# A change to a kernel

A Trainium2 kernel in Tile. Each change is traced through the code before it is run; then its result is given, and at the end why.

## The inputs

From the reference program:

~~~python
D_MODEL = 1024
BATCH = 1
SEQ = 512
DEPTH = 2
N_MIXERS = 2
N_GLA = (DEPTH + 1) // 2
N_MLA = DEPTH // 2
EPS = 1e-6
GLA_HEADS = 4
GLA_DK = D_MODEL // 2 // GLA_HEADS
GLA_DV = D_MODEL // GLA_HEADS
GLA_GATE_RANK = 16
GLA_TAU = 16.0
GLA_CHUNK = 64
MLA_HEADS = 8
MLA_NOPE = 128
MLA_ROPE = 64
MLA_VDIM = 128
MLA_Q_RANK = 384
MLA_KV_RANK = 256
ROPE_THETA = 10000.0
Q_BLOCK = 128
D_FF = -(-8 * D_MODEL // (3 * 256)) * 256
DEPTH_2 = 1
POOL_WIDTH = D_MODEL // 2
POOL_GROUPS = 4
POOL_GROUP_WIDTH = POOL_WIDTH // POOL_GROUPS
POOL_WINDOWS = (2, 4, 8, 16)
CONV_WIDTH = D_MODEL // 2
CONV_KERNEL = 31
N_BRANCHES = 2
IN_WIDTH = POOL_WIDTH + 2 * CONV_WIDTH + N_BRANCHES * D_MODEL
PEER_HEADS = 8
PEER_KEY_DIM = 256
PEER_HALF_DIM = PEER_KEY_DIM // 2
N_KEYS = 128
N_EXPERTS = N_KEYS * N_KEYS
PEER_TOPK_HALF = 16
PEER_TOPK = 16
PEER_CHUNK = 128
N_MOD = 6
_drawn_inputs = setup_inputs
def setup_inputs(seed=0):
    out = dict(first_inputs(seed))
    for name, value in second_inputs(seed + 1).items():
        if name != "x":
            out[name + "_2"] = value
    return out
def setup_inputs(seed=0):
    import zlib
    import numpy as np
    out = dict(_drawn_inputs(seed))
    spreads = {}
    factors = {'norm_mix': 2.87,
     'norm_ffn': 2.754,
     'gla_g_out': 4.477,
     'mla_g_q': 8.0,
     'mla_g_kv': 8.0,
     'final_norm': 2.723,
     'ada_b_2': 5.742,
     'norm1_g_2': 4.989,
     'b_in_2': 34.98,
     'pool_scale_2': 6.468,
     'dw_bias_2': 64.0,
     'conv_ln_g_2': 46.677,
     'conv_ln_b_2': 64.0,
     'norm2_g_2': 19.119}
    for name, (base, spread) in spreads.items():
        noise = np.random.default_rng([zlib.crc32(name.encode()), seed]).standard_normal(out[name].shape)
        drawn = base * np.exp(spread * noise) if base else spread * noise
        out[name] = __import__('jax').numpy.asarray(drawn.astype(out[name].dtype))
    for name, factor in factors.items():
        out[name] = (out[name] * factor).astype(out[name].dtype)
    return out
~~~

## The kernel

This version passes the check below. Parts that the changes do not touch are left out, as marked.

~~~python
from contextlib import ExitStack
import numpy as np
import concourse.bass as bass
import concourse.tile as tile
from concourse import mybir
from concourse._compat import with_exitstack
F32 = mybir.dt.float32
# ... lines 8 to 13 stand in the diff
DRAM = bass.MemoryType.DRAM
P = 128
S = 512
D = 1024
KD = 8
NT = 4
# ... lines 20 to 22 left out
UB = 16
GLA_H = 4
MLA_H = 8
LEVELS = (64, 32, 16, 8, 4, 2, 1)
WINDOWS = (2, 4, 8, 16)
# ... lines 28 to 33 stand in the diff
    return np.arange(a, a + P)
def _blocks():
    seq = []
    def mat(name, layer, rows, cols):
        for k in range(rows):
            seq.append((name, layer, k, cols))
    glr = np.full(P, -1)
    glr[:16] = 3072 + np.arange(16)
    mat("gla_w_in", 0, KD, glr)
# ... lines 43 to 54 stand in the diff
        for half in range(2):
            for i in range(half * 11, half * 11 + 11):
                mat("ffn_w_in", layer, KD, _r(i * P))
                mat("ffn_w_in", layer, KD, _r(DFF + i * P))
            for n in range(8):
# ... lines 60 to 66 stand in the diff
    mat("mla_w_in", 0, KD, np.concatenate([e + 1, e, e + 1, e]))
    for h in range(MLA_H):
        mat("mla_w_kv_up", 0, 2, _r(h * 256))
    seq.extend([("pad",)] * ((-len(seq)) % 4))
    for half in range(2):
# ... lines 72 to 110 left out
VOFF = {}
_o = 0
for _n, _k in _VECS:
    VOFF[_n] = _o
    _o += _k
NV = _o
C_ID, C_IO, C_CM, C_PR, C_FR, C_SG = 0, 128, 256, 384, 448, 449
NC_ = 450
@with_exitstack
def block_kernel(ctx, tc, x_in, wst, vec, cst, gmask, smask, pos, ada1, ada2, wgate, keys, ust, vex, out):
    nc = tc.nc
    V, A_, T_, G_, SP = nc.vector, nc.scalar, nc.tensor, nc.gpsimd, nc.sync
    const = ctx.enter_context(tc.tile_pool(name="const", bufs=1))
    keep = ctx.enter_context(tc.tile_pool(name="keep", bufs=1))
# ... lines 125 to 130 stand in the diff
    vt = const.tile([P, NV], F32, name="vt")
    SP.dma_start(vt, vec)
    ct = const.tile([P, NC_], F32, name="ct")
    SP.dma_start(ct, cst)
    ident = ct[:, C_ID:C_ID + P]
# ... lines 136 to 138 left out
    def vc(name, i, n=1):
        return vt[:, VOFF[name] + i:VOFF[name] + i + n]
    x = [keep.tile([P, S], F32, name=f"x{k}") for k in range(KD)]
    hh = [keep.tile([P, S], F32R, name=f"hh{k}") for k in range(KD)]
    hl = [keep.tile([P, S], F32R, name=f"hl{k}") for k in range(KD)]
# ... lines 144 to 146 left out
    def split(hi, lo, src):
        A_.copy(hi, src)
        V.tensor_sub(lo, src, hi.bitcast(F32))
    def blk(name, n=1):
        while SEQ[state["i"]][0] == "pad":
            state["i"] += 1
        i = state["i"]
        assert SEQ[i][0] == name, (SEQ[i], name)
# ... lines 155 to 161 stand in the diff
            split(whi, wlo, raw)
            state["u"], state["hi"], state["lo"] = u, whi, wlo
        state["i"] = i + n
        s = slice(o * P, (o + n) * P)
        return state["hi"][:, s], state["lo"][:, s]
    def mm3(out_, wh, wl, ah, al, first, last):
        T_.matmul(out_, wh, ah, start=first, stop=False)
        T_.matmul(out_, wh, al, start=False, stop=False)
        T_.matmul(out_, wl, ah, start=False, stop=last)
    def proj(name, ah, al, tag="mm"):
        p = bank(tag)
        n = len(ah)
        for k in range(n):
            wh, wl = blk(name)
            mm3(p, wh, wl, ah[k], al[k], k == 0, k == n - 1)
        return p
    def silu_c(name, l):
        s = sm.tile([P, KD], F32, name=f"sc{l}", bufs=1)
        A_.activation(s, vc(name, 0, KD), AF.Silu)
# ... lines 181 to 200 stand in the diff
        V.scalar_tensor_tensor(o, sc_, 1.0, g, op0=ALU.add, op1=ALU.mult)
        return o
    def rsqrt(src, n, mul, tag):
        v = sm.tile([P, 16], F32, tag=f"rv{tag}", name="rv")[:, :n]
        i = sm.tile([P, 16], I32, tag=f"ri{tag}", name="ri")[:, :n]
        y = sm.tile([P, 16], F32, tag=f"ry{tag}", name="ry")[:, :n]
        t = sm.tile([P, 16], F32, tag=f"rt{tag}", name="rt")[:, :n]
        V.tensor_scalar(v, src, mul, EPS, op0=ALU.mult, op1=ALU.add)
        V.tensor_single_scalar(i, v.bitcast(I32), 1, op=ALU.logical_shift_right)
        V.tensor_scalar(y.bitcast(I32), i, -1.0, float(0x5f3759df), op0=ALU.mult, op1=ALU.add)
        V.tensor_scalar(v, v, -0.5, None, op0=ALU.mult)
        for _ in range(3):
            V.tensor_mul(t, y, y)
            V.tensor_mul(t, t, v)
            V.scalar_tensor_tensor(y, t, 1.5, y, op0=ALU.add, op1=ALU.mult)
        return y
    def colsums(p, col, sqs):
        for c in range(NT):
            for i, s in enumerate(sqs):
                T_.matmul(p[:, col + c:col + c + 1], s[:, c * P:(c + 1) * P], ones,
                          start=i == 0, stop=i == len(sqs) - 1)
    def bcast(y, col):
        p = bank("acc")
        for c in range(NT):
            T_.transpose(p[:, c * P:(c + 1) * P], y[:, col + c:col + c + 1].to_broadcast([P, P]), ident)
        return p
    class Sq:
        def __init__(self, pool, tag):
            self.pool, self.tag, self.n = pool, tag, 0
            self.acc = None
        def add(self, src, scale=None, last=False):
            s = self.pool.tile([P, S], F32, tag=f"sq{self.tag}", bufs=2, name="sq")
            kw = {} if scale is None else {"scale": scale}
            A_.activation(s, src, AF.Square, **kw)
            if self.acc is None:
                self.acc = s
                self.parts = [s]
            elif last:
                self.parts = [self.acc, s]
            else:
                if self.n == 1:
                    a = self.pool.tile([P, S], F32, tag=f"sa{self.tag}", bufs=1, name="sa")
                    V.tensor_add(a, self.acc, s)
                    self.acc = a
                else:
                    V.tensor_add(self.acc, self.acc, s)
                self.parts = [self.acc]
# ... lines 248 to 254 stand in the diff
                                   op0=ALU.add, op1=ALU.subtract)
    def norm_mod(sq, gain, shift):
        p = bank("acc")
        colsums(p, 0, sq.parts)
        modulated(bcast(rsqrt(p[:, :NT], NT, 1.0 / D, "n"), 0), gain, shift)
# ... lines 260 to 312 stand in the diff
                    s = slice(c * P, (c + 1) * P)
# ... lines 314 to 405 stand in the diff
                for i in range(11):
                    p = proj("ffn_w_in", hh, hl)
                    s = fp.tile([P, S], F32, tag="s", bufs=2, name="s")
                    A_.activation(s, p, AF.Silu)
                    p = proj("ffn_w_in", hh, hl)
                    V.tensor_mul(s, s, p)
                    a = fp.tile([P, S], F32R, name=f"fh{i}")
                    c = fp.tile([P, S], F32R, name=f"fl{i}")
# ... lines 414 to 432 stand in the diff
        SP.dma_start(posi, pos.to_broadcast([P, S]))
        ang = mp.tile([P, S], F32, tag="m1", name="ang")
        V.tensor_copy(ang, posi)
        V.tensor_scalar(ang, ang, ct[:, C_FR:C_FR + 1], None, op0=ALU.mult)
        cosT = mp.tile([P, S], F32, name="cosT")
        sinT = mp.tile([P, S], F32, name="sinT")
        MAGIC = 12582912.0
        tp = 2.0 * np.pi
        parts = []
        r_ = tp
        for _ in range(5):
# ... lines 444 to 449 left out
        V.tensor_scalar(tq, tq, MAGIC, 2048.0, op0=ALU.subtract, op1=ALU.mult)
# ... lines 451 to 454 left out
        V.tensor_scalar(tw, tw, MAGIC, None, op0=ALU.subtract)
        V.scalar_tensor_tensor(ang, tw, -parts[0], ang, op0=ALU.mult, op1=ALU.add)
        for i in range(1, 5):
            V.scalar_tensor_tensor(ang, tq, -parts[i], ang, op0=ALU.mult, op1=ALU.add)
            V.scalar_tensor_tensor(ang, tw, -parts[i], ang, op0=ALU.mult, op1=ALU.add)
        PI = 3.1415925
        V.tensor_scalar(ang, ang, PI, -PI, op0=ALU.min, op1=ALU.max)
        A_.activation(sinT, ang, AF.Sin)
        V.tensor_scalar(sinT, sinT, ct[:, C_SG:C_SG + 1], None, op0=ALU.mult)
        V.tensor_scalar(tw, ang, float(np.pi / 2), None, op0=ALU.add)
        V.tensor_scalar(tq, tw, float(np.pi), -tp, op0=ALU.is_gt, op1=ALU.mult)
# ... lines 466 to 505 stand in the diff
        vn = [mp.tile([P, 1024], F32, name=f"mv{c}") for c in range(NT)]
        for half in range(2):
            pv = [bank("acc") for _ in range(NT)]
            for k in range(2):
# ... lines 510 to 533 stand in the diff
                po = bank("acc")
                for qb in range(NT):
                    n = (qb + 1) * P
                    qs = slice(qb * P, (qb + 1) * P)
                    sc = bank("mm")
                    T_.matmul(sc[:, :n], qn[:, qs], kn[h][:, :n], start=True, stop=False)
                    T_.matmul(sc[:, :n], qr[rr, qs], kr[rr, :n], start=False, stop=True)
                    V.tensor_add(sc[:, qs], sc[:, qs], cm)
# ... lines 542 to 573 stand in the diff
        if n == KD - 1:
            p = bank("acc")
            colsums(p, 0, sq.parts)
            colsums(p, NT, sg.parts)
    r1 = rsqrt(p[:, :NT], NT, 1.0 / D, "n")
    m2 = sm.tile([P, NT], F32, name="m2", bufs=1)
# ... lines 580 to 585 stand in the diff
    modulated(bcast(r2, 0), gains(2, 0, vc("norm1_g_2", 0, KD)), mods[2][:, 0:KD])
    with tc.tile_pool(name="b2", bufs=1) as bp:
        PADC = TAPS - 1
        glu = []
        for n in range(4):
            p = proj("w_in_2", hh, hl)
            t = bp.tile([P, PADC + S], F32, name=f"glu{n}")
            V.memset(t[:, :PADC], 0.0)
            A_.activation(t[:, PADC:], p, AF.Identity, bias=vc("b_in_2", 4 + n))
            glu.append(t)
# ... lines 596 to 609 stand in the diff
            while sh < w:
                nx = bp.tile([P, 16 + S], F32, tag="pq", bufs=2, name="pq")
# ... lines 612 to 618 stand in the diff
            V.tensor_sub(mean[:, :16], e, pt[:, 16:32])
            a = bp.tile([P, S], F32R, name=f"ph{g}")
            c = bp.tile([P, S], F32R, name=f"pl{g}")
            split(a, c, mean)
            ph_.append(a)
            pl_.append(c)
        sg = []
        for n in range(16):
            p = proj("w_in_2", hh, hl)
# ... lines 628 to 647 stand in the diff
            p = proj("pool_up_2", ph_, pl_)
            V.tensor_mul(sg[n], sg[n], p)
        p = bank("acc")
        colsums(p, 0, yc)
# ... lines 652 to 658 stand in the diff
        p = bank("acc")
        colsums(p, 0, s3.parts)
# ... lines 661 to 667 stand in the diff
        for n in range(8):
            p = proj("conv_out_2", ph_, pl_)
# ... lines 670 to 681 stand in the diff
        IT = [pp.tile([P, S], F32, name=f"it{i}") for i in range(3)]
        gd = dr.tile([S // TS, P, P, TS], F32, name="gd")
        with tc.tile_pool(name="sel", bufs=1) as sp:
            VV = [sp.tile([P, PH, 2, 16], F32, name=f"vv{c}") for c in range(NT)]
            II = [sp.tile([P, PH, 2, 16], U32, name=f"ii{c}") for c in range(NT)]
            TOP = [sp.tile([P, PH, 16], F32, name=f"top{c}") for c in range(NT)]
            PO = [sp.tile([P, PH, 16], U32, name=f"po{c}") for c in range(NT)]
            for h in range(PH):
# ... lines 690 to 695 left out
                for c in range(NT):
# ... lines 697 to 700 left out
                    for half in range(2):
                        s = p[:, half * P:(half + 1) * P]
                        v_, i_ = VV[c][:, h, half, :], II[c][:, h, half, :]
# ... lines 704 to 720 left out
            for c in range(NT):
                cs = slice(c * P, (c + 1) * P)
# ... lines 723 to 752 left out
            for s in range(S // TS):
# ... lines 754 to 769 left out
                SP.dma_start(gd[s], sg_)
        with tc.tile_pool(name="exp", bufs=1) as ep:
            for g in range(P // GJ):
                Wh, Wl = [], []
                for j2 in range(g * GJ // 2, (g + 1) * GJ // 2):
# ... lines 775 to 781 stand in the diff
                    split(uh, ul, raw)
                    for jj in range(2):
                        p = bank("mm")
                        for k in range(KD):
                            o = (jj * KD + k) * P
                            mm3(p, uh[:, o:o + P], ul[:, o:o + P], hh[k], hl[k], k == 0, k == KD - 1)
# ... lines 788 to 791 left out
                        wh = ep.tile([P, S], F32R, tag="wh_", bufs=12, name="wh_")
                        wl = ep.tile([P, S], F32R, tag="wl_", bufs=12, name="wl_")
                        split(wh, wl, a)
                        Wh.append(wh)
                        Wl.append(wl)
# ... lines 797 to 803 stand in the diff
                        vh = wp.tile([P, 2048], F32R, tag="whi", name="whi")
                        vl = wp.tile([P, 2048], F32R, tag="wlo", name="wlo")
                        split(vh, vl, raw)
                        for j in range(4):
                            for dd in range(4):
                                o = j * 512 + dd * P
                                i = j4 * 4 + j
# ... lines 811 to 817 stand in the diff
    colsums(p, 0, sq.parts)
    rs = bcast(rsqrt(p[:, :NT], NT, 1.0 / D, "n"), 0)
    for k in range(KD):
        V.scalar_tensor_tensor(x[k], x[k], vc("final_g_2", k), rs, op0=ALU.mult, op1=ALU.mult)
        SP.dma_start(out[k * P:(k + 1) * P, :], x[k])
# ... lines 823 to 842 left out
def _constants():
    c = np.zeros((P, NC_), np.float32)
    i = np.arange(P)
    c[:, C_ID:C_ID + P] = np.eye(P)
    c[:, C_IO:C_IO + P] = i
    c[:, C_CM:C_CM + P] = np.where(i[None, :] <= i[:, None], 0.0, -1.0e30)
    for g, w in enumerate(WINDOWS):
# ... lines 850 to 856 stand in the diff
    gm[:, 7] = np.eye(P)
    sm = np.ones((P, S), np.float32)
    sm[:, ::P] = 0.0
    return c, gm, sm
def kernel(**inputs):
# ... lines 862 to 865 left out
    cst, gm, smk = _constants()
# ... lines 867 to 884 left out
    args = [nc.dram_tensor(k, v.shape, mybir.dt.from_np(v.dtype), kind="ExternalInput").ap()
            for k, v in arrays.items()]
    args.append(nc.dram_tensor("out_0_dram", (D, S), F32, kind="ExternalOutput").ap())
# ... lines 888 to 892 left out
~~~

## The check

Each version is built for the chip and then run in the instruction-level simulator with its race detector on. The run must end, and the outputs must be finite and agree with the reference within bounds. A version can fail by a data race, a semaphore race, a deadlock, NaN or inf, wrong values, a read of memory that it has not written, or a refusal by the build. The simulator fills memory that was never written with NaN and refuses most reads of bytes that still belong to an earlier tile. Tile gives a tile its slot at its first write; tiles of one tag take their slots in the order in which the code first writes them, while other ready work may be reordered; a deadlock over slots is found when the kernel is built.

## Change 1, to the kernel above

~~~diff
--- before.py
+++ after.py
@@ -8,6 +8,7 @@
 F32R = mybir.dt.float32r
 I32 = mybir.dt.int32
 U32 = mybir.dt.uint32
+U8 = mybir.dt.uint8
 AF = mybir.ActivationFunctionType
 ALU = mybir.AluOpType
 PSUM = bass.MemoryType.PSUM
@@ -28,6 +29,7 @@
 TAPS = 31
 PH = 8
 GJ = 8
+RAW = 3
 JG = 4
 TS = 32
 def _r(a):
@@ -43,12 +45,12 @@
     for h in range(GLA_H):
         mat("gla_w_in", 0, KD, _r(h * P))
         mat("gla_w_in", 0, KD, _r(512 + h * P))
-    for n in range(8):
-        mat("gla_w_in", 0, KD, _r(2048 + n * P))
     for half in range(2):
         for k in range(KD):
             for c in range(4):
                 seq.append(("gla_w_in", 0, k, _r(1024 + half * 512 + c * P)))
+        for n in range(4):
+            mat("gla_w_in", 0, KD, _r(2048 + (half * 4 + n) * P))
     for n in range(8):
         mat("gla_w_out", 0, KD, _r(n * P))
     def ffn(layer):
@@ -60,7 +62,7 @@
                 for k in range(half * 11, half * 11 + 11):
                     seq.append(("ffn_w_out", layer, k, _r(n * P)))
     ffn(0)
-    for n in range(5):
+    for n in (3, 4, 0, 1, 2):
         mat("mla_w_in", 0, KD, _r(n * P))
     e = 640 + 2 * np.arange(32)
     mat("mla_w_in", 0, KD, np.concatenate([e, e + 1, e, e + 1]))
@@ -125,6 +127,8 @@
     wp = ctx.enter_context(tc.tile_pool(name="wp", bufs=2))
     sm = ctx.enter_context(tc.tile_pool(name="sm", bufs=2))
     ps = ctx.enter_context(tc.tile_pool(name="ps", bufs=1, space=PSUM))
+    main = ExitStack()
+    mn = main.enter_context(tc.tile_pool(name="mn", bufs=1))
     dr = ctx.enter_context(tc.tile_pool(name="dr", bufs=1, space=DRAM))
     def bank(tag="mm"):
         return ps.tile([P, S], F32, tag=tag, bufs=4, name=tag)
@@ -155,7 +159,7 @@
         u, o = divmod(i, UB)
         assert o + n <= UB
         if state.get("u") != u:
-            raw = wp.tile([P, UB * P], F32, tag="raw", bufs=3, name="raw")
+            raw = wp.tile([P, UB * P], F32, tag="raw", bufs=RAW, name="raw")
             SP.dma_start(raw, wst[u])
             whi = wp.tile([P, UB * P], F32R, tag="whi", name="whi")
             wlo = wp.tile([P, UB * P], F32R, tag="wlo", name="wlo")
@@ -181,20 +185,28 @@
         return s
     def ada(l, w, sc, bias, pieces=range(6)):
         for p in pieces:
-            acc = wp.tile([P, D], F32, tag="acc", bufs=1, name="acc")
-            for k2 in range(KD // 2):
-                raw = wp.tile([P, 2, D], F32, tag="raw", bufs=3, name="raw")
-                SP.dma_start(raw, w[k2 * 2 * P:(k2 + 1) * 2 * P, p * D:(p + 1) * D].rearrange("(k p) n -> p k n", p=P))
-                for i in range(2):
-                    k = 2 * k2 + i
-                    if k == 0:
-                        V.tensor_scalar(acc, raw[:, i], sc[:, 0:1], None, op0=ALU.mult)
-                    else:
-                        V.scalar_tensor_tensor(acc, raw[:, i], sc[:, k:k + 1], acc, op0=ALU.mult, op1=ALU.add)
+            acc = mn.tile([P, D], F32, tag="acc", bufs=1, name="acc")
+            for k in range(KD):
+                raw = mn.tile([P, D], F32, tag="araw", bufs=2, name="araw")
+                SP.dma_start(raw, w[k * P:(k + 1) * P, p * D:(p + 1) * D])
+                if k == 0:
+                    V.tensor_scalar(acc, raw, sc[:, 0:1], None, op0=ALU.mult)
+                else:
+                    V.scalar_tensor_tensor(acc, raw, sc[:, k:k + 1], acc, op0=ALU.mult, op1=ALU.add)
+                if k < KD - 1:
+                    yield
             pm = bank("acc")
             for n in range(8):
                 T_.matmul(pm[:, n:n + 1], acc[:, n * P:(n + 1) * P], ones, start=True, stop=True)
             V.tensor_add(mods[l][:, p * 8:(p + 1) * 8], pm[:, :8], bias[:, p * 8:(p + 1) * 8])
+            yield
+    side = {"g": iter(())}
+    def step(n=1):
+        for _ in range(n):
+            next(side["g"], None)
+    def rest():
+        for _ in side["g"]:
+            pass
     def gains(l, which, g):
         o = sca[:, (l * 2 + which) * KD:(l * 2 + which + 1) * KD]
         sc_ = mods[l][:, (1 + 3 * which) * KD:(2 + 3 * which) * KD]
@@ -248,7 +260,7 @@
             self.n += 1
     def modulated(rs, gain, shift):
         for k in range(KD):
-            t = sm.tile([P, S], F32, tag="tmp", bufs=2, name="tmp")
+            t = mn.tile([P, S], F32, tag="tmp", bufs=2, name="tmp")
             V.scalar_tensor_tensor(t, x[k], gain[:, k:k + 1], rs, op0=ALU.mult, op1=ALU.mult)
             A_.activation(hh[k], t, AF.Identity, bias=shift[:, k:k + 1])
             V.scalar_tensor_tensor(hl[k], t, shift[:, k:k + 1], hh[k].bitcast(F32),
@@ -260,53 +272,118 @@
     def residual(n, p, gate):
         V.scalar_tensor_tensor(x[n], p, gate[:, n:n + 1], x[n], op0=ALU.mult, op1=ALU.add)
     sc0 = silu_c("c", 0)
-    ada(0, ada1[0], sc0, vc("ada_b", 0, 48), [0, 1])
-    sq = Sq(sm, "a")
+    sq = Sq(mn, "a")
     for k in range(KD):
         SP.dma_start(x[k], x_in[k * P:(k + 1) * P, :])
         sq.add(x[k], last=k == KD - 1)
+    side["g"] = ada(0, ada1[0], sc0, vc("ada_b", 0, 48), [1, 0])
+    rest()
+    side["g"] = ada(0, ada1[0], sc0, vc("ada_b", 0, 48), range(2, 6))
     norm_mod(sq, gains(0, 0, vc("norm_mix", 0, KD)), mods[0][:, 0:KD])
     with tc.tile_pool(name="gla", bufs=1) as gp:
-        gm = gp.tile([P, 8, P], I32, name="gm")
+        gm = gp.tile([P, 8, P], U8, name="gm")
         SP.dma_start(gm, gmask)
-        smk = gp.tile([P, S], F32, tag="at", bufs=2, name="smk")
+        smk = gp.tile([P, S], F32, tag="at", bufs=3, name="smk")
         SP.dma_start(smk, smask)
-        wg = gp.tile([16, S], F32, tag="kn", bufs=2, name="wg")
+        wg = gp.tile([16, S], F32, tag="kn", bufs=3, name="wg")
         SP.dma_start(wg, wgate)
-        vn = [gp.tile([P, 1024], F32, name=f"vn{c}") for c in range(NT)]
-        sr = [gp.tile([P, S], F32, name=f"sr{n}") for n in range(8)]
         p = proj("gla_w_in", hh, hl)
-        glr = gp.tile([16, S], F32, tag="kn", bufs=2, name="glr")
+        glr = gp.tile([16, S], F32, tag="kn", bufs=3, name="glr")
         A_.copy(glr, p[:16, :])
-        q, kk, b = [], [], []
-        for h in range(GLA_H):
+        def gate(h):
             z = bank("acc")
             T_.matmul(z, wg[:, h * P:(h + 1) * P], glr, start=True, stop=True)
             bg = vc("gla_b_gate", h)
-            az = gp.tile([P, S], F32, tag="lv", bufs=4, name="az")
-            mz = gp.tile([P, S], F32, tag="lv", bufs=4, name="mz")
-            bh = gp.tile([P, S], F32, tag="b", bufs=4, name="b")
+            az = gp.tile([P, S], F32, tag="lv", bufs=3, name="az")
+            mz = gp.tile([P, S], F32, tag="lv", bufs=3, name="mz")
+            bh = gp.tile([P, S], F32, tag="b", bufs=3, name="b")
             A_.activation(az, z, AF.Abs, bias=bg)
             V.tensor_scalar(mz, z, bg, 0.0, op0=ALU.add, op1=ALU.min)
             A_.activation(az, az, AF.Exp, scale=-1.0)
             A_.activation(az, az, AF.Ln, bias=1.0)
             V.tensor_sub(mz, mz, az)
             V.tensor_tensor_scan(bh, smk, mz, 0.0, op0=ALU.mult, op1=ALU.add)
-            b.append(bh)
-        for h in range(GLA_H):
-            p = proj("gla_w_in", hh, hl)
-            qh = gp.tile([P, S], F32, tag="q", bufs=3, name="q")
-            A_.activation(qh, p, AF.Copy, scale=float(P) ** -0.5)
-            p = proj("gla_w_in", hh, hl)
-            kh = gp.tile([P, S], F32, tag="k", bufs=3, name="k")
-            A_.copy(kh, p)
-            q.append(qh)
-            kk.append(kh)
-        for n in range(8):
-            p = proj("gla_w_in", hh, hl)
-            A_.activation(sr[n], p, AF.Silu)
-        for half in range(2):
-            pv = [bank("acc") for _ in range(NT)]
+            return bh
+        def intra(b, q, k):
+            b4 = b.rearrange("p (c i) -> p c i", c=NT)
+            last = b4[:, :, P - 1:P]
+            qx = gp.tile([P, S], F32, tag="qi", bufs=3, name="qi")
+            A_.activation(qx, b, AF.Exp, scale=1.0 / 16)
+            G_.tensor_mul(qx, qx, q)
+            el = gp.tile([P, NT], F32, tag="el", bufs=3, name="el")
+            A_.activation(el, last, AF.Exp, scale=1.0 / 16)
+            kx = gp.tile([P, S], F32, tag="lv", bufs=3, name="kx")
+            G_.tensor_sub(kx.rearrange("p (c i) -> p c i", c=NT), last.to_broadcast([P, NT, P]), b4)
+            A_.activation(kx, kx, AF.Exp, scale=1.0 / 16)
+            G_.tensor_mul(kx, kx, k)
+            p = bank("acc")
+            for c in range(NT):
+                T_.transpose(p[:, c * P:(c + 1) * P], kx[:, c * P:(c + 1) * P], ident)
+            kn = gp.tile([P, S], F32, tag="kn", bufs=3, name="kn")
+            A_.copy(kn, p)
+            a = gp.tile([P, S], F32, tag="at", bufs=3, name="at")
+            G_.memset(a, 0.0)
+            a4 = a.rearrange("p (c i) -> p c i", c=NT)
+            for li, s in enumerate(LEVELS + (0,)):
+                p = bank("acc")
+                if s:
+                    e = gp.tile([P, S], F32, tag="lv", bufs=3, name="e")
+                    g = S // (2 * s)
+                    ev = e.rearrange("p (g two s) -> p g two s", two=2, s=s)
+                    bv = b.rearrange("p (g two s) -> p g two s", two=2, s=s)
+                    ref = bv[:, :, 0, s - 1:s].to_broadcast([P, g, s])
+                    G_.tensor_sub(ev[:, :, 1, :], bv[:, :, 1, :], ref)
+                    G_.tensor_sub(ev[:, :, 0, :], ref, bv[:, :, 0, :])
+                    A_.activation(e, e, AF.Exp, scale=1.0 / 16)
+                    qv = q.rearrange("p (g two s) -> p g two s", two=2, s=s)
+                    kv = k.rearrange("p (g two s) -> p g two s", two=2, s=s)
+                    V.tensor_mul(ev[:, :, 1, :], ev[:, :, 1, :], qv[:, :, 1, :])
+                    V.tensor_mul(ev[:, :, 0, :], ev[:, :, 0, :], kv[:, :, 0, :])
+                    le, ri = e, e
+                else:
+                    le, ri = k, q
+                for c in range(NT):
+                    cs = slice(c * P, (c + 1) * P)
+                    T_.matmul(p[:, cs], le[:, cs], ri[:, cs], start=True, stop=True)
+                V.copy_predicated(a4, gm[:, li:li + 1, :].to_broadcast([P, NT, P]),
+                                  p.rearrange("p (c i) -> p c i", c=NT))
+            return a, qx, kn, el
+        def output(h, vn, sr, a, qx, kn, el):
+            st = None
+            po = [bank("acc"), bank("acc")]
+            w = (h % 2) * 256
+            for c in range(NT):
+                cs = slice(c * P, (c + 1) * P)
+                for vv in range(2):
+                    if c:
+                        T_.matmul(po[vv][:, cs], st[:, vv * P:(vv + 1) * P], qx[:, cs], start=True, stop=False)
+                    T_.matmul(po[vv][:, cs], vn[c][:, w + vv * P:w + (vv + 1) * P], a[:, cs],
+                              start=c == 0, stop=True)
+                if c < NT - 1:
+                    pk = bank("mm")
+                    T_.matmul(pk[:, :256], kn[:, cs], vn[c][:, w:w + 256], start=True, stop=True)
+                    sn = gp.tile([P, 256], F32, tag="st", bufs=2, name="st")
+                    if c:
+                        V.scalar_tensor_tensor(sn, st, el[:, c:c + 1], pk[:, :256], op0=ALU.mult, op1=ALU.add)
+                    else:
+                        V.tensor_copy(sn, pk[:, :256])
+                    st = sn
+            hs = Sq(mn, "a")
+            o2 = []
+            for vv in range(2):
+                o = gp.tile([P, S], F32, tag="o", bufs=4, name="o")
+                A_.copy(o, po[vv])
+                hs.add(o, last=vv == 1)
+                o2.append(o)
+            p = bank("acc")
+            colsums(p, 0, hs.parts)
+            rs = bcast(rsqrt(p[:, :NT], NT, 1.0 / 256, "o"), 0)
+            for vv in range(2):
+                V.scalar_tensor_tensor(o2[vv], o2[vv], vc("gla_g_out", vv), rs, op0=ALU.mult, op1=ALU.mult)
+                G_.tensor_mul(o2[vv], sr[vv], o2[vv])
+            return o2
+        def values():
+            pv = [bank("mm") for _ in range(NT)]
             for k in range(KD):
                 wh, wl = blk("gla_w_in", 4)
                 for c in range(NT):
@@ -314,92 +391,50 @@
                     T_.matmul(pv[c], hh[k][:, s], wh, start=k == 0, stop=False)
                     T_.matmul(pv[c], hl[k][:, s], wh, start=False, stop=False)
                     T_.matmul(pv[c], hh[k][:, s], wl, start=False, stop=k == KD - 1)
+            out_ = []
             for c in range(NT):
-                A_.copy(vn[c][:, half * 512:(half + 1) * 512], pv[c])
+                v_ = gp.tile([P, S], F32, tag="vn", bufs=5, name="vn")
+                A_.copy(v_, pv[c])
+                out_.append(v_)
+            return out_
+        ins = []
         for h in range(GLA_H):
-            b4 = b[h].rearrange("p (c i) -> p c i", c=NT)
-            last = b4[:, :, P - 1:P]
-            qx = gp.tile([P, S], F32, tag="qi", bufs=2, name="qi")
-            A_.activation(qx, b[h], AF.Exp, scale=1.0 / 16)
-            V.tensor_mul(qx, qx, q[h])
-            el = gp.tile([P, NT], F32, tag="el", bufs=2, name="el")
-            A_.activation(el, last, AF.Exp, scale=1.0 / 16)
-            kx = gp.tile([P, S], F32, tag="lv", bufs=4, name="kx")
-            V.tensor_sub(kx.rearrange("p (c i) -> p c i", c=NT), last.to_broadcast([P, NT, P]), b4)
-            A_.activation(kx, kx, AF.Exp, scale=1.0 / 16)
-            V.tensor_mul(kx, kx, kk[h])
-            p = bank("acc")
-            for c in range(NT):
-                T_.transpose(p[:, c * P:(c + 1) * P], kx[:, c * P:(c + 1) * P], ident)
-            kn = gp.tile([P, S], F32, tag="kn", bufs=2, name="kn")
-            A_.copy(kn, p)
-            a = gp.tile([P, S], F32, tag="at", bufs=2, name="at")
-            V.memset(a, 0.0)
-            a4 = a.rearrange("p (c i) -> p c i", c=NT)
-            for li, s in enumerate(LEVELS + (0,)):
-                p = bank("mm")
-                if s:
-                    e = gp.tile([P, S], F32, tag="lv", bufs=4, name="e")
-                    g = S // (2 * s)
-                    ev = e.rearrange("p (g two s) -> p g two s", two=2, s=s)
-                    bv = b[h].rearrange("p (g two s) -> p g two s", two=2, s=s)
-                    ref = bv[:, :, 0, s - 1:s].to_broadcast([P, g, s])
-                    V.tensor_sub(ev[:, :, 1, :], bv[:, :, 1, :], ref)
-                    V.tensor_sub(ev[:, :, 0, :], ref, bv[:, :, 0, :])
-                    A_.activation(e, e, AF.Exp, scale=1.0 / 16)
-                    qv = q[h].rearrange("p (g two s) -> p g two s", two=2, s=s)
-                    kv = kk[h].rearrange("p (g two s) -> p g two s", two=2, s=s)
-                    V.tensor_mul(ev[:, :, 1, :], ev[:, :, 1, :], qv[:, :, 1, :])
-                    V.tensor_mul(ev[:, :, 0, :], ev[:, :, 0, :], kv[:, :, 0, :])
-                    le, ri = e, e
-                else:
-                    le, ri = kk[h], q[h]
-                for c in range(NT):
-                    cs = slice(c * P, (c + 1) * P)
-                    T_.matmul(p[:, cs], le[:, cs], ri[:, cs], start=True, stop=True)
-                V.copy_predicated(a4, gm[:, li:li + 1, :].to_broadcast([P, NT, P]),
-                                  p.rearrange("p (c i) -> p c i", c=NT))
-            st = None
-            po = [bank("acc"), bank("acc")]
-            for c in range(NT):
-                cs = slice(c * P, (c + 1) * P)
-                for vv in range(2):
-                    vs = slice(h * 256 + vv * P, h * 256 + (vv + 1) * P)
-                    if c:
-                        T_.matmul(po[vv][:, cs], st[:, vv * P:(vv + 1) * P], qx[:, cs], start=True, stop=False)
-                    T_.matmul(po[vv][:, cs], vn[c][:, vs], a[:, cs], start=c == 0, stop=True)
-                if c < NT - 1:
-                    pk = bank("mm")
-                    T_.matmul(pk[:, :256], kn[:, cs], vn[c][:, h * 256:(h + 1) * 256], start=True, stop=True)
-                    sn = gp.tile([P, 256], F32, tag="st", bufs=2, name="st")
-                    if c:
-                        V.scalar_tensor_tensor(sn, st, el[:, c:c + 1], pk[:, :256], op0=ALU.mult, op1=ALU.add)
-                    else:
-                        V.tensor_copy(sn, pk[:, :256])
-                    st = sn
-            hs = Sq(sm, "a")
-            o2 = []
-            for vv in range(2):
-                o = gp.tile([P, S], F32, tag="o", bufs=2, name="o")
-                A_.copy(o, po[vv])
-                hs.add(o, last=vv == 1)
-                o2.append(o)
-            p = bank("acc")
-            colsums(p, 0, hs.parts)
-            rs = bcast(rsqrt(p[:, :NT], NT, 1.0 / 256, "o"), 0)
-            for vv in range(2):
-                n = 2 * h + vv
-                V.scalar_tensor_tensor(o2[vv], o2[vv], vc("gla_g_out", vv), rs, op0=ALU.mult, op1=ALU.mult)
-                V.tensor_mul(sr[n], sr[n], o2[vv])
-                split(hh[n], hl[n], sr[n])
-        ada(0, ada1[0], sc0, vc("ada_b", 0, 48), range(2, 6))
-        sq = Sq(sm, "a")
+            b = gate(h)
+            p = proj("gla_w_in", hh, hl)
+            qh = gp.tile([P, S], F32, tag="q", bufs=4, name="q")
+            A_.activation(qh, p, AF.Copy, scale=float(P) ** -0.5)
+            p = proj("gla_w_in", hh, hl)
+            kh = gp.tile([P, S], F32, tag="k", bufs=4, name="k")
+            A_.copy(kh, p)
+            step(2)
+            ins.append(intra(b, qh, kh))
+        og = []
+        for half in range(2):
+            vn = values()
+            sr = []
+            for n in range(4):
+                p = proj("gla_w_in", hh, hl)
+                t = gp.tile([P, S], F32, tag="sr", bufs=4, name="sr")
+                A_.activation(t, p, AF.Silu)
+                sr.append(t)
+                step(2)
+            for hj in range(2):
+                h = 2 * half + hj
+                if h == 2:
+                    for i, o in enumerate(og):
+                        split(hh[i], hl[i], o)
+                    og = []
+                og += output(h, vn, sr[2 * hj:2 * hj + 2], *ins[h])
+        rest()
+        for i, o in enumerate(og):
+            split(hh[4 + i], hl[4 + i], o)
+        sq = Sq(mn, "a")
         for n in range(8):
             p = proj("gla_w_out", hh, hl)
             residual(n, p, mods[0][:, 16:24])
             sq.add(x[n], last=n == KD - 1)
     norm_mod(sq, gains(0, 1, vc("norm_ffn", 0, KD)), mods[0][:, 24:32])
-    def ffn(l, mid):
+    def ffn(l):
         with tc.tile_pool(name=f"ffn{l}", bufs=1) as fp:
             for half in range(2):
                 fh, fl = [], []
@@ -414,19 +449,17 @@
                     split(a, c, s)
                     fh.append(a)
                     fl.append(c)
+                    step(3)
                 for n in range(8):
                     p = proj("ffn_w_out", fh, fl)
                     residual(n, p, mods[l][:, 40:48])
                     if half:
                         yield n, fp
-                if not half:
-                    mid()
-    def mid0():
-        sc = silu_c("c", 0)
-        ada(1, ada1[1], sc, vc("ada_b", 48, 48))
-    sq = Sq(sm, "a")
-    for n, _ in ffn(0, mid0):
+    side["g"] = ada(1, ada1[1], sc0, vc("ada_b", 48, 48))
+    sq = Sq(mn, "a")
+    for n, _ in ffn(0):
         sq.add(x[n], last=n == KD - 1)
+    rest()
     norm_mod(sq, gains(1, 0, vc("norm_mix", KD, KD)), mods[1][:, 0:KD])
     with tc.tile_pool(name="mla", bufs=1) as mp:
         posi = mp.tile([P, S], I32, tag="m0", name="posi")
@@ -466,40 +499,39 @@
         V.tensor_add(tw, tw, tq)
         V.tensor_scalar(tw, tw, PI, -PI, op0=ALU.min, op1=ALU.max)
         A_.activation(cosT, tw, AF.Sin)
-        cq = []
-        s1, s2 = Sq(sm, "a"), Sq(sm, "a")
+        cq = {}
         pst = bank("acc")
-        for n in range(5):
-            p = proj("mla_w_in", hh, hl)
-            c = mp.tile([P, S], F32, tag=f"m{n}", name="cq")
-            A_.copy(c, p)
-            (s1 if n < 3 else s2).add(c, last=n in (2, 4))
-            cq.append(c)
-            if n == 2:
-                colsums(pst, 0, s1.parts)
+        ch, cl = {}, {}
+        def latent(ns, col, width, gname, tag):
+            sq = Sq(mn, "a")
+            for i, n in enumerate(ns):
+                p = proj("mla_w_in", hh, hl)
+                c = mp.tile([P, S], F32, tag=f"m{n}", name="cq")
+                A_.copy(c, p)
+                sq.add(c, last=i == len(ns) - 1)
+                cq[n] = c
+            colsums(pst, col, sq.parts)
+            rs = bcast(rsqrt(pst[:, col:col + NT], NT, 1.0 / width, tag), 0)
+            for i, n in enumerate(ns):
+                V.scalar_tensor_tensor(cq[n], cq[n], vc(gname, i), rs, op0=ALU.mult, op1=ALU.mult)
+                kw = {"tag": "pT", "bufs": 4} if n > 2 else {}
+                ch[n] = mp.tile([P, S], F32R, name=f"ch{n}", **kw)
+                cl[n] = mp.tile([P, S], F32R, name=f"cl{n}", **kw)
+                split(ch[n], cl[n], cq[n])
+        latent((3, 4), 0, 256, "mla_g_kv", "o")
+        latent((0, 1, 2), NT, 384, "mla_g_q", "n")
+        cqh, cql = [ch[n] for n in range(3)], [cl[n] for n in range(3)]
+        ckh, ckl = [ch[3], ch[4]], [cl[3], cl[4]]
         pa = proj("mla_w_in", hh, hl)
         kr = mp.tile([P, S], F32, name="kr")
         V.tensor_mul(kr, pa, cosT)
         pb = proj("mla_w_in", hh, hl)
-        t = sm.tile([P, S], F32, tag="tmp", bufs=2, name="tmp")
+        t = mn.tile([P, S], F32, tag="tmp", bufs=2, name="tmp")
         V.tensor_mul(t, pb, sinT)
         V.tensor_add(kr, kr, t)
-        colsums(pst, NT, s2.parts)
-        yq = rsqrt(pst[:, :NT], NT, 1.0 / 384, "n")
-        yk = rsqrt(pst[:, NT:2 * NT], NT, 1.0 / 256, "o")
-        bk, bq = bcast(yk, 0), bcast(yq, 0)
-        ch, cl = [], []
-        for n in range(5):
-            g = vc("mla_g_q", n) if n < 3 else vc("mla_g_kv", n - 3)
-            V.scalar_tensor_tensor(cq[n], cq[n], g, bq if n < 3 else bk, op0=ALU.mult, op1=ALU.mult)
-            a = mp.tile([P, S], F32R, name=f"ch{n}")
-            c = mp.tile([P, S], F32R, name=f"cl{n}")
-            split(a, c, cq[n])
-            ch.append(a)
-            cl.append(c)
         kn = []
         for h in range(MLA_H):
-            p = proj("mla_w_kv_up", ch[3:], cl[3:])
+            p = proj("mla_w_kv_up", ckh, ckl)
             t = mp.tile([P, S], F32, tag=f"m{h}", name="kn")
             A_.copy(t, p)
             kn.append(t)
@@ -510,24 +542,24 @@
                 wh, wl = blk("mla_w_kv_up", 4)
                 for c in range(NT):
                     s = slice(c * P, (c + 1) * P)
-                    T_.matmul(pv[c], ch[3 + k][:, s], wh, start=k == 0, stop=False)
-                    T_.matmul(pv[c], cl[3 + k][:, s], wh, start=False, stop=False)
-                    T_.matmul(pv[c], ch[3 + k][:, s], wl, start=False, stop=k == 1)
+                    T_.matmul(pv[c], ckh[k][:, s], wh, start=k == 0, stop=False)
+                    T_.matmul(pv[c], ckl[k][:, s], wh, start=False, stop=False)
+                    T_.matmul(pv[c], ckh[k][:, s], wl, start=False, stop=k == 1)
             for c in range(NT):
                 A_.copy(vn[c][:, half * 512:(half + 1) * 512], pv[c])
         scale = 192.0 ** -0.5
         cm = ct[:, C_CM:C_CM + P]
         for j in range(4):
-            pa = proj("mla_w_q_up", ch[:3], cl[:3])
+            pa = proj("mla_w_q_up", cqh, cql)
             qr = mp.tile([P, S], F32, tag="qr", bufs=2, name="qr")
             V.tensor_mul(qr, pa, cosT)
-            pb = proj("mla_w_q_up", ch[:3], cl[:3])
-            t = sm.tile([P, S], F32, tag="tmp", bufs=2, name="tmp")
+            pb = proj("mla_w_q_up", cqh, cql)
+            t = mn.tile([P, S], F32, tag="tmp", bufs=2, name="tmp")
             V.tensor_mul(t, pb, sinT)
             V.tensor_add(qr, qr, t)
             for hj in range(2):
                 h = 2 * j + hj
-                p = proj("mla_w_q_up", ch[:3], cl[:3])
+                p = proj("mla_w_q_up", cqh, cql)
                 qn = mp.tile([P, S], F32, tag="qn", bufs=2, name="qn")
                 A_.copy(qn, p)
                 rr = slice(hj * 64, hj * 64 + 64)
@@ -542,32 +574,30 @@
                     mx = sm.tile([P, 4], F32, tag="mx", bufs=4, name="mx")
                     V.reduce_max(mx[:, 0:1], sc[:, :n], axis=mybir.AxisListType.X)
                     V.tensor_scalar(mx[:, 1:2], mx[:, 0:1], -scale, None, op0=ALU.mult)
-                    pr = mp.tile([P, S], F32, tag="pr", bufs=2, name="pr")
+                    pr = mp.tile([P, S], F32, tag="pr", bufs=4, name="pr")
                     A_.activation(pr[:, :n], sc[:, :n], AF.Exp, bias=mx[:, 1:2], scale=scale,
                                   accum_out=mx[:, 2:3])
                     V.reciprocal(mx[:, 3:4], mx[:, 2:3])
                     V.tensor_scalar(pr[:, :n], pr[:, :n], mx[:, 3:4], None, op0=ALU.mult)
-                    pt = bank("mm")
+                    pt = bank("acc")
                     for kb in range(qb + 1):
                         T_.transpose(pt[:, kb * P:(kb + 1) * P], pr[:, kb * P:(kb + 1) * P], ident)
-                    pT = mp.tile([P, S], F32, tag="pT", bufs=2, name="pT")
+                    pT = mp.tile([P, S], F32, tag="pT", bufs=4, name="pT")
                     V.tensor_copy(pT[:, :n], pt[:, :n])
                     for kb in range(qb + 1):
                         T_.matmul(po[:, qs], vn[kb][:, h * P:(h + 1) * P], pT[:, kb * P:(kb + 1) * P],
                                   start=kb == 0, stop=kb == qb)
                 A_.copy(hh[h], po)
                 V.tensor_sub(hl[h], po, hh[h].bitcast(F32))
-        sq = Sq(sm, "a")
+        sq = Sq(mn, "a")
         for n in range(8):
             p = proj("mla_w_out", hh, hl)
             residual(n, p, mods[1][:, 16:24])
             sq.add(x[n], last=n == KD - 1)
     norm_mod(sq, gains(1, 1, vc("norm_ffn", KD, KD)), mods[1][:, 24:32])
-    def mid1():
-        sc = silu_c("c_2", 1)
-        ada(2, ada2, sc, vc("ada_b_2", 0, 48))
-    sq, sg = Sq(sm, "a"), Sq(None, "b")
-    for n, fp in ffn(1, mid1):
+    side["g"] = ada(2, ada2, silu_c("c_2", 1), vc("ada_b_2", 0, 48))
+    sq, sg = Sq(mn, "a"), Sq(None, "b")
+    for n, fp in ffn(1):
         sg.pool = fp
         sq.add(x[n], last=n == KD - 1)
         sg.add(x[n], scale=vc("final_norm", n), last=n == KD - 1)
@@ -580,6 +610,7 @@
     V.tensor_mul(m2, r1, r1)
     V.tensor_mul(m2, m2, p[:, NT:2 * NT])
     r2 = rsqrt(m2, NT, 1.0 / D, "o")
+    rest()
     rs = bcast(r1, 0)
     for k in range(KD):
         V.scalar_tensor_tensor(x[k], x[k], vc("final_norm", k), rs, op0=ALU.mult, op1=ALU.mult)
@@ -596,14 +627,26 @@
         yc = []
         for n in range(4):
             p = proj("w_in_2", hh, hl)
-            t = sm.tile([P, S], F32, tag="tmp", bufs=2, name="tmp")
+            t = mn.tile([P, S], F32, tag="tmp", bufs=2, name="tmp")
             A_.activation(t, p, AF.Sigmoid, bias=vc("b_in_2", 8 + n))
             V.tensor_mul(glu[n][:, PADC:], glu[n][:, PADC:], t)
+        def conv():
+            for n in range(4):
+                y = bp.tile([P, S], F32, name=f"yc{n}")
+                kx = VOFF["dw_kernel_2"] + n * TAPS
+                yc.append(y)
+                V.tensor_scalar(y, glu[n][:, 0:S], vt[:, kx:kx + 1], vc("dw_bias_2", n), op0=ALU.mult, op1=ALU.add)
+                for j in range(1, TAPS):
+                    V.scalar_tensor_tensor(y, glu[n][:, j:j + S], vt[:, kx + j:kx + j + 1], y,
+                                           op0=ALU.mult, op1=ALU.add)
+                    yield
+        side["g"] = conv()
         ph_, pl_ = [], []
         for g in range(4):
             p = proj("w_in_2", hh, hl)
+            step(6)
             w = WINDOWS[g]
-            pt = bp.tile([P, 16 + S], F32, tag="pp", bufs=3, name="pp")
+            pt = bp.tile([P, 16 + S], F32, tag="pp", bufs=2, name="pp")
             G_.memset(pt[:, :16], 0.0)
             A_.activation(pt[:, 16:], p, AF.Identity, bias=vc("b_in_2", g))
             cur, sh = pt, 1
@@ -612,7 +655,7 @@
                 G_.memset(nx[:, :16], 0.0)
                 G_.tensor_add(nx[:, 16:], cur[:, 16:], cur[:, 16 - sh:16 + S - sh])
                 cur, sh = nx, sh * 2
-            mean = bp.tile([P, S], F32, tag="pm", bufs=2, name="pm")
+            mean = bp.tile([P, S], F32, tag="pm", bufs=1, name="pm")
             V.scalar_tensor_tensor(mean, cur[:, 16:], 1.0 / w, pt[:, 16:], op0=ALU.mult, op1=ALU.subtract)
             e = sm.tile([P, 16], F32, tag="e16", name="e16")
             V.tensor_mul(e, cur[:, 16:32], ct[:, C_PR + 16 * g:C_PR + 16 * g + 16])
@@ -628,20 +671,14 @@
             t = bp.tile([P, S], F32, name=f"sg{n}")
             A_.activation(t, p, AF.Sigmoid, bias=vc("b_in_2", 12 + n))
             sg.append(t)
-        for n in range(4):
-            y = bp.tile([P, S], F32, name=f"yc{n}")
-            kx = VOFF["dw_kernel_2"] + n * TAPS
-            V.tensor_scalar(y, glu[n][:, 0:S], vt[:, kx:kx + 1], vc("dw_bias_2", n), op0=ALU.mult, op1=ALU.add)
-            for j in range(1, TAPS):
-                V.scalar_tensor_tensor(y, glu[n][:, j:j + S], vt[:, kx + j:kx + j + 1], y,
-                                       op0=ALU.mult, op1=ALU.add)
-            yc.append(y)
+            step(7)
+        rest()
         mh, ml = [], []
         for g in range(4):
             p = bank("mm")
             wh, wl = blk("pool_w_2")
             mm3(p, wh, wl, ph_[g], pl_[g], True, True)
-            t = sm.tile([P, S], F32, tag="tmp", bufs=2, name="tmp")
+            t = mn.tile([P, S], F32, tag="tmp", bufs=2, name="tmp")
             A_.activation(t, p, AF.Copy, scale=vc("pool_scale_2", g))
             split(ph_[g], pl_[g], t)
         for n in range(8):
@@ -652,7 +689,7 @@
         mu = sm.tile([P, NT], F32, name="mu", bufs=1)
         V.tensor_scalar(mu, p[:, :NT], 1.0 / 512, None, op0=ALU.mult)
         mb = bcast(mu, 0)
-        s3 = Sq(sm, "a")
+        s3 = Sq(mn, "a")
         for n in range(4):
             V.tensor_sub(yc[n], yc[n], mb)
             s3.add(yc[n], last=n == 3)
@@ -661,7 +698,7 @@
         rs = bcast(rsqrt(p[:, :NT], NT, 1.0 / 512, "n"), 0)
         for n in range(4):
             V.scalar_tensor_tensor(yc[n], yc[n], vc("conv_ln_g_2", n), rs, op0=ALU.mult, op1=ALU.mult)
-            t = sm.tile([P, S], F32, tag="tmp", bufs=2, name="tmp")
+            t = mn.tile([P, S], F32, tag="tmp", bufs=2, name="tmp")
             A_.activation(t, yc[n], AF.Sigmoid, bias=vc("conv_ln_b_2", n))
             V.scalar_tensor_tensor(yc[n], yc[n], vc("conv_ln_b_2", n), t, op0=ALU.add, op1=ALU.mult)
             split(ph_[n], pl_[n], yc[n])
@@ -670,12 +707,13 @@
             V.tensor_mul(sg[8 + n], sg[8 + n], p)
             V.tensor_add(sg[n], sg[n], sg[8 + n])
             split(hh[n], hl[n], sg[n])
-        sq = Sq(sm, "a")
+        sq = Sq(mn, "a")
         for n in range(8):
             p = proj("w_out_2", hh, hl)
             residual(n, p, mods[2][:, 16:24])
             sq.add(x[n], last=n == KD - 1)
     norm_mod(sq, gains(2, 1, vc("norm2_g_2", 0, KD)), mods[2][:, 24:32])
+    main.close()
     with tc.tile_pool(name="peer", bufs=1) as pp:
         ky = pp.tile([P, 2, P], F32, name="ky")
         SP.dma_start(ky, keys)
@@ -775,7 +813,7 @@
                     if j2 % (JG // 2) == 0:
                         gt = ep.tile([P, S // TS, JG, TS], F32, tag="gt", bufs=2, name="gt")
                         SP.dma_start(gt, gd[:, :, 2 * j2:2 * j2 + JG, :].rearrange("s p j t -> p s j t"))
-                    raw = wp.tile([P, 2048], F32, tag="raw", bufs=3, name="raw")
+                    raw = wp.tile([P, 2048], F32, tag="raw", bufs=RAW, name="raw")
                     SP.dma_start(raw, ust[j2])
                     uh = wp.tile([P, 2048], F32R, tag="whi", name="whi")
                     ul = wp.tile([P, 2048], F32R, tag="wlo", name="wlo")
@@ -797,7 +835,7 @@
                 for half in range(2):
                     acc = [bank("acc") for _ in range(4)]
                     for j4 in range(GJ // 4):
-                        raw = wp.tile([P, 2048], F32, tag="raw", bufs=3, name="raw")
+                        raw = wp.tile([P, 2048], F32, tag="raw", bufs=RAW, name="raw")
                         r0 = (g * GJ + j4 * 4) * P
                         SP.dma_start(raw.rearrange("p (j d) -> p j d", j=4),
                                      vex[r0:r0 + 4 * P, half * 512:(half + 1) * 512].rearrange("(j p) d -> p j d", p=P))
@@ -811,7 +849,8 @@
                                 mm3(acc[dd], vh[:, o:o + P], vl[:, o:o + P], Wh[i], Wl[i], i == 0, i == GJ - 1)
                     for dd in range(4):
                         residual(half * 4 + dd, acc[dd], mods[2][:, 40:48])
-    sq = Sq(sm, "a")
+    fin = ctx.enter_context(tc.tile_pool(name="fin", bufs=1))
+    sq = Sq(fin, "a")
     for n in range(KD):
         sq.add(x[n], last=n == KD - 1)
     p = bank("acc")
@@ -850,7 +889,7 @@
         c[:, C_PR + 16 * g:C_PR + 16 * g + 16] = 1.0 / np.minimum(np.arange(1, 17), w)
     c[:, C_FR] = (10000.0 ** (-np.arange(0, 64, 2) / 64)).astype(np.float32)[i % 32]
     c[:, C_SG] = np.where(i % 64 < 32, -1.0, 1.0)
-    gm = np.zeros((P, 8, P), np.int32)
+    gm = np.zeros((P, 8, P), np.uint8)
     for n, s in enumerate(LEVELS):
         lo, up = (i // s) % 2 == 0, (i // s) % 2 == 1
         gm[:, n] = lo[:, None] & up[None, :] & ((i // (2 * s))[:, None] == (i // (2 * s))[None, :])
~~~

### Trace

1. The hunks in order.
   - `U8`, `RAW = 3`: a dtype and a name for the old literal.
   - `_blocks`: the r-gate columns now follow each value half (four blocks per half); the `mla_w_in` order is 3, 4, 0, 1, 2.
   - `main`/`mn`: a new SBUF pool taking `acc`, `tmp` and the `Sq` tiles, plus `araw` with 2 slots.
   - `ada`: a generator driven by `step`/`rest`.
   - GLA: `gate`, `intra`, `output`, `values`; tags `at`, `kn`, `qi`, `el`, `b`, `lv` with 3 slots, `q`, `k`, `sr`, `o` with 4, `vn` with 5. The level products move to the `acc` banks and the value products to `mm`. Several ops move to GpSimd, and the mask becomes uint8.
   - `ffn`: `step(3)` replaces `mid`.
   - MLA: `latent`; the latents' `ch`/`cl` for n of 3 and 4 share tag `pT`; `pr` and `pT` get 4 slots; `pt` moves to `acc`.
   - Second block: `conv` as a generator; `pp` has 2 slots, `pm` 1.
   - `main.close()` before `peer`; a `fin` pool at the end; uint8 masks on the host.

2. Weight order. Each `proj("gla_w_in")` takes 8 blocks. After the gate block come four q/k pairs, then per half 32 value blocks and 4 × 8 gate blocks. The code calls the gate projection, four heads of two `proj`, then per half `values()` and four `proj`. These agree. `latent((3, 4), …)` then `latent((0, 1, 2), …)` matches `(3, 4, 0, 1, 2)`.

3. Is `ada` complete before `mods` is read? Pieces `[1, 0]` are drained by `rest()` before the first `norm_mod`. Pieces 2 to 5 make 4 × 8 = 32 yields; GLA takes 4 × 2 + 8 × 2 = 24, then `rest()` runs before `mods[0][:, 16:24]` is read. Layer 1 has 48 yields; `ffn` steps 22 × 3 = 66, so it is exhausted. Layer 2 has the same count, with `rest()` as well. `mods[0][:, 40:48]` is written before `ffn(0)`. This closes.

4. The `acc` tile in `ada`, with one slot, is read by eight matmuls into `pm` before the next piece overwrites it. `pm` takes an `acc` bank and `V.tensor_add` frees it. Nothing is held across a yield except `acc` and a consumed `araw`.

5. GpSimd operands. `G_.tensor_mul(qx, qx, q)`, `G_.tensor_sub(kx…)`, `G_.memset(a, 0.0)` and `G_.tensor_mul(o2[vv], sr[vv], o2[vv])` use only SBUF tiles. The Trainium skill's GPSIMD page forbids PSUM, and no PSUM tile is among them. `copy_predicated`, which reads PSUM `p`, stays on the Vector engine.

6. Slots of GLA tag `at`, `bufs=3`. First writes in code order: `smk`, then `a` of heads 0, 1, 2, 3. When is each released?
   - `smk` is read by `V.tensor_tensor_scan(bh, smk, mz, …)` in every `gate(h)`, last in `gate(3)`.
   - `a` of head h is read by `T_.matmul(po[vv][:, cs], vn[c]…, a[:, cs], …)` in `output(h)`.
   - The loop is `b = gate(h)` … `ins.append(intra(b, qh, kh))` for all four heads, and only afterwards `output`. `intra` contains no `yield`, so its instructions are recorded at the call.

7. By hand:
   - head 0: `smk` in slot 0, a0 in slot 1;
   - head 1: a1 in slot 2;
   - head 2: `gate(2)` reads `smk`, and `G_.memset(a, 0.0)` for a2 is the fourth first write.

   Slot 0 is still needed by `gate(3)`, slot 1 by `output(0)`, slot 2 by `output(1)`. So a2 waits for `gate(3)` or `output(0)`, both later in the code. This is a deadlock only if those cannot run ahead of a2's users.

8. Can `gate(3)` run ahead? It begins `z = bank("acc")`. The tag `acc` has 4 banks, first written in code order. Between a2 and that z, `intra(2)` takes one `acc` bank for each of eight levels: `for li, s in enumerate(LEVELS + (0,)): p = bank("acc")`. Each is read by `V.copy_predicated(a4, …)`, which needs a2, as `a4` views it and the memset must come first. Four level products at most can be written; the fifth needs one of those banks back, and its reader needs a2. The z of `gate(3)` comes after the eighth in tag order. So z waits for a level bank, that bank waits for `copy_predicated`, that waits for a2, a2 waits for `smk`'s last scan, and the scan waits for z. The cycle is closed.

9. Can `output(0)` run ahead instead and free a0? Its inputs could exist: `values()` uses `mm` banks. But `po = [bank("acc"), bank("acc")]` also comes after the levels of `intra(2)` and `intra(3)` in tag order, so it waits on the same banks. That exit is shut too. Had `smk` been free, head 3 would still fail: a0 to a3 are four live tiles in three slots, and `intra(3)`'s eight `acc` banks stand before `po`.

10. Tag `kn`, `bufs=3`, asks the same question. `wg` and `glr` live until the matmul of `gate(3)`, and `kn` of head 0 until `output(0)`. So `kn` of head 1 has no slot, and `A_.copy(kn, p)` waits with one `acc` bank held. The other three banks could still rotate over head 1's levels since a1 has a slot, but if ScalarE's order puts later activations behind that copy the jam comes there. Either way `intra(2)` does not get through, so this only tightens the jam.

11. `qi` and `el`, `bufs=3`: the tiles of heads 0 to 2 live until their outputs, so head 3 waits for `output(0)`. The level path does not read `qx`, so alone these need not close a cycle. `b`: head 0's last reader is inside `intra(0)`, so three slots suffice for that tag.

12. Remaining places. MLA `pT`: ch3, cl3, ch4, cl4 fill the four slots and are last read by the `kv_up` value matmuls, before any attention `pT` is written; this closes. `conv` yields 4 × 30 = 120; the steps give 4 × 6 + 16 × 7 = 136, and `rest()` follows before `yc` is summed. `yc` fills through the same list object. The SBUF total cannot be formed, as pool lines are left out; the GLA pool itself shrinks. After `main.close()` the last user of `mn` is `norm_mod`, and the final `Sq` uses `fin`.

13. Weighing. The one fault found is the slot cycle at a2 through tags `at` and `acc`. It depends on counts alone, not timing: three live tiles in three slots, and eight level banks in order before z and `po` with four banks. Every schedule that keeps tag order meets it, and it arises while the kernel is built, ahead of any value being computed. The forecast is a deadlock.

Verdict before the run: it deadlocks (chance of passing: 4 in 100).

### Result

The version deadlocked.

~~~text
DeadlockException: Deadlock detected!
Tile at_782 (needed by I-783, InstMemset from kernel.py::325) is waiting for a slot of tag 'at' (without tag= or offset=, a tile's tag is its name) of pool 'gla' (bufs=3); all of that tag's slots are held by at_412, at_597, smk_281.
Tile araw_1256 (needed by I-1257, InstDMACopy from kernel.py::191) is waiting for a slot of tag 'araw' (without tag= or offset=, a tile's tag is its name) of pool 'mn' (bufs=2); all of that tag's slots are held by araw_1217, araw_1220.
Tile acc_1216 (needed by I-1219, InstTensorScalarPtr from kernel.py::193) is waiting for a slot of tag 'acc' (without tag= or offset=, a tile's tag is its name) of pool 'mn' (bufs=1); all of that tag's slots are held by acc_389.
Tile whi_1570 (needed by I-1572, InstTensorCopy from kernel.py::152) is waiting for a slot of tag 'whi' (without tag= or offset=, a tile's tag is its name) of pool 'wp' (bufs=2); all of that tag's slots are held by whi_1298, whi_1516.
Tile st_1366 (needed by I-1367, InstTensorScalarPtr from kernel.py::367) is waiting for a slot of tag 'st' (without tag= or offset=, a tile's tag is its name) of pool 'gla' (bufs=2); all of that tag's slots are held by st_1350, st_1358.
Tile raw_1983 (needed by I-1984, InstDMACopy from kernel.py::163) is waiting for a slot of tag 'raw' (without tag= or offset=, a tile's tag is its name) of pool 'wp' (bufs=3); all of that tag's slots are held by raw_1568, raw_1641, raw_1713.
Tile mm_1486 (needed by I-1490, InstMatmult from kernel.py::391) is waiting for a slot of tag 'mm' (without tag= or offset=, a tile's tag is its name) of pool 'ps' (bufs=4); all of that tag's slots are held by mm_1364, mm_1419, mm_1427, mm_1435.
Tile acc_832 (needed by I-839, InstMatmult from kernel.py::347) is waiting for a slot of tag 'acc' (without tag= or offset=, a tile's tag is its name) of pool 'ps' (bufs=4); all of that tag's slots are held by acc_784, acc_796, acc_808, acc_820.
[cut]
~~~

## Trying a fix

Steps 6 to 11 found it: `at_782` is head 2's `a`, and `smk_281`, `at_412` and `at_597` hold the three slots; `acc_832` waits on four level banks. The printed message is cut. A repair must delay `intra` for later heads, also for `kn`, `qi` and `el`, without extra slots.

~~~diff
--- before.py
+++ after.py
@@ -408,5 +408,7 @@
             A_.copy(kh, p)
             step(2)
-            ins.append(intra(b, qh, kh))
+            ins.append((b, qh, kh) if h else intra(b, qh, kh))
+        for h in (1, 2):
+            ins[h] = intra(*ins[h])
         og = []
         for half in range(2):
@@ -426,4 +428,6 @@
                     og = []
                 og += output(h, vn, sr[2 * hj:2 * hj + 2], *ins[h])
+                if h == 0:
+                    ins[3] = intra(*ins[3])
         rest()
         for i, o in enumerate(og):
~~~

Code order now fits every GLA count: before `gate(3)`, `at` holds `smk` and one `a`, `kn` holds `wg`, `glr` and one `kn`; afterwards three heads fill `at`, `kn`, `qi` and `el`, and `output(0)` frees a set for head 3. Tag `b` keeps three live tiles, `q` and `k` four. No space is added. The remaining risk is a fault the deadlock hid, such as the uint8 mask; a pass is likely. Chance of passing: 83 in 100.

The patched version passed the check.

The run shows that with this order no other fault is left that the check finds; the version was not run on a chip. The patch cures it; what it gives up is recording `intra` of heads 1 to 3 in the loop of the `q` and `k` projections. The first text's "must delay `intra` for later heads, also for `kn`, `qi` and `el`, without extra slots" asks too much: `kn`, `qi` and `el` close no cycle, and by the count head 1 needed no delay. One extra slot, `bufs=4` on both `at` tiles, would also do by the count. Neither was run, and the printed lines do not show whether SBUF has room for the extra slot. Its "`q` and `k` four" is wrong as a count of live tiles: the tiles of head 0 are last read in `intra(0)`, so three are live, in four slots.

## Why change 1 failed

Tiles of one tag are first written in code order, the stated rule of the check, so a release that needs a later `acc` bank cannot overtake a tile that blocks earlier banks of that tag.

Before change 1, `at` had only two slots, but all gates ran first, which freed `smk`, and each head's `po` matmuls followed its levels in the same trip.

On a chip. The build stops while the instructions are being ordered, so no program exists and nothing reaches a chip.

The trace in hindsight. Steps 6 to 9 decided it, not "Steps 6 to 11" as the first text has it.

Step 10 is false: "`kn` of head 1 has no slot" and "waits with one `acc` bank held". The only readers of `kn` are the `pk` matmuls, which write `mm` banks, and those of head 0 are not behind `acc`. The message has `st_1366` and `mm_1364` of head 0, and `mm_1419`, `mm_1427`, `mm_1435`, likely of head 1. So `kn` of head 0 was read out and its slot passed on, likely twice. All four `acc` banks belong to levels, none to a transpose. So "this only tightens the jam" is false too: `kn` had no part in it.

The second fault of step 9, four `a` tiles in three slots, is absent from the patched version, which calls `intra` for head 3 only after `output` of head 0.

To carry over. When a loop is split so that a tile made in one loop is read in a later one, count the live tiles of its tag over all trips, borrowers such as `smk` included. Then check whether each release needs the waiting tile itself, or a slot in SBUF or PSUM that comes later in a tag already blocked by the waiting tile.
